# A change to a kernel

A Trainium2 kernel in Tile. Each change is traced through the code before it is run; then its result is given, and at the end why.

## The inputs

From the reference program:

~~~python
D_MODEL = 1024
BATCH = 1
SEQ = 512
DEPTH = 2
DEC_BATCH = 8
DEC_SEQ = 8
PAST_LEN = 2048
PAGE_SIZE = 128
N_A_LAYERS = DEPTH // 2
N_B_LAYERS = DEPTH - N_A_LAYERS
EXPAND = 2
D_INNER = EXPAND * D_MODEL
A_HEAD_K = 128
A_HEADS = D_INNER // A_HEAD_K
A_HEAD_V = D_INNER // A_HEADS
A_CHUNK = 32
B_HEAD_DIM = 64
B_HEADS = D_INNER // B_HEAD_DIM
B_KV_HEADS = B_HEADS // 8
B_GROUP = B_HEADS // B_KV_HEADS
WINDOW = 128
KV_WIDTH = 2 * B_KV_HEADS * B_HEAD_DIM
EPS = 1e-6
F32 = jnp.float32
kernel_name = 'yoco_hgrn2_swa_sink_step'
_drawn_inputs = setup_inputs
def setup_inputs(seed: int = 0) -> dict:
    key = jax.random.key(seed)
    ks = jax.random.split(key, 17)
    nrm = lambda k, shape, s=1.0: s * jax.random.normal(k, shape, F32)
    wb = min(WINDOW, PAST_LEN)
    return {
        'x_prompt': nrm(ks[0], (BATCH, SEQ, D_MODEL)),
        'x_sample': nrm(ks[1], (DEC_BATCH, DEC_SEQ, D_MODEL)),
        'state_hgrn': nrm(ks[2], (N_A_LAYERS, DEC_BATCH, A_HEADS, A_HEAD_K, A_HEAD_V), 0.3),
        'cache_kv_window': nrm(ks[3], (DEC_BATCH, wb, 2, B_KV_HEADS, B_HEAD_DIM)),
        'w_in_a': nrm(ks[4], (N_A_LAYERS, D_MODEL, 4 * D_INNER), D_MODEL ** -0.5),
        'w_out_a': nrm(ks[5], (N_A_LAYERS, D_INNER, D_MODEL), D_INNER ** -0.5),
        'norm_a': 1.0 + nrm(ks[6], (N_A_LAYERS, D_MODEL), 0.02),
        'onorm_a': 1.0 + nrm(ks[7], (N_A_LAYERS, A_HEAD_V), 0.02),
        'lower_bounds_a': 1.0 + nrm(ks[8], (N_A_LAYERS, D_INNER), 0.5),
        'norm_kv': 1.0 + nrm(ks[9], (D_MODEL,), 0.02),
        'w_kv': nrm(ks[10], (D_MODEL, KV_WIDTH), D_MODEL ** -0.5),
        'w_in_b': nrm(ks[11], (N_B_LAYERS, D_MODEL, 2 * D_INNER), D_MODEL ** -0.5),
        'w_out_b': nrm(ks[12], (N_B_LAYERS, D_INNER, D_MODEL), D_INNER ** -0.5),
        'norm_b': 1.0 + nrm(ks[13], (N_B_LAYERS, D_MODEL), 0.02),
        'sinks_b': nrm(ks[14], (N_B_LAYERS, B_HEADS)),
        'norm_f': 1.0 + nrm(ks[15], (D_MODEL,), 0.02),
    }
def setup_inputs(seed=0):
    import zlib
    import numpy as np
    out = dict(_drawn_inputs(seed))
    spreads = {}
    factors = {'state_hgrn': 2.936,
     'onorm_a': 5.14,
     'norm_kv': 2.845,
     'norm_b': 8.0,
     'sinks_b': 7.788,
     'norm_f': 2.846}
    for name, (base, spread) in spreads.items():
        noise = np.random.default_rng([zlib.crc32(name.encode()), seed]).standard_normal(out[name].shape)
        drawn = base * np.exp(spread * noise) if base else spread * noise
        out[name] = jnp.asarray(drawn.astype(out[name].dtype))
    for name, factor in factors.items():
        out[name] = (out[name] * factor).astype(out[name].dtype)
    return out
~~~

## The kernel

This version passes the check below. Parts that the changes do not touch are left out, as marked.

~~~python
import itertools
import math
from contextlib import ExitStack
import concourse.bass as bass
import concourse.tile as tile
from concourse import mybir
from concourse._compat import with_exitstack
from concourse.masks import make_identity
F32 = mybir.dt.float32
F32R = mybir.dt.float32r
I32 = mybir.dt.int32
U8 = mybir.dt.uint8
# ... lines 13 to 15 left out
P = 128
D = 1024
KT = D // P
LP = 512
DB = 8
DL = 8
LS = DB * DL
T = LP + LS
HN = T // 2
DI = 2048
NH = 16
NC = LP // P
NHB = 32
HD = 64
NG = 4
EPS = 1e-6
NEG = -1e30
CLAMP = 20.0
# ... lines 34 to 41 stand in the diff
SUM_POOL = (1, 2, 3, 4, 5)
FILL = 2
# ... lines 44 to 51 stand in the diff
    a = t if isinstance(t, bass.AP) else t[:, :]
    pd = a.ap[0]
    return bass.AP(
        tensor=a.tensor,
        offset=a.offset + p0 * pd[0] + off,
        ap=[[pd[0], pd[1] if np_ is None else np_]] + [list(d) for d in dims],
    )
@with_exitstack
# ... lines 60 to 84 left out
):
    nc = tc.nc
    act, dve, pool, pe, sp = nc.scalar, nc.vector, nc.gpsimd, nc.tensor, nc.sync
    act.preload_act_table_set("natural_log_exp_and_others")
    cst = ctx.enter_context(tc.tile_pool(name="cst", bufs=1))
    wts = ctx.enter_context(tc.tile_pool(name="wts", bufs=2))
    res = ctx.enter_context(tc.tile_pool(name="res", bufs=1))
    pactx = ctx.enter_context(ExitStack())
    ps = {
        "m": pactx.enter_context(tc.tile_pool(name="psm", bufs=2, space=PSUM)),
        "x": pactx.enter_context(tc.tile_pool(name="psx", bufs=4, space=PSUM)),
    }
    def misc(name):
        return ps["x"].tile([P, 512], F32, tag="x", name=name)
    def main(name):
        return ps["m"].tile([P, 2, 512], F32, tag="m", name=name)
    def half(name):
        return ps["m"].tile([P, 512], F32, tag="m", name=name)
    def early(by=EARLY):
        return tc.high_priority(offset=by)
    ident = cst.tile([P, P], F32, name="ident")
# ... lines 106 to 138 left out
    ):
        sp.dma_start(vecs[row : row + n, :], ap)
        vcol[name] = (row, n)
        row += n
    pv = misc("pv")
    pe.transpose(pv[:, :64], vecs, ident[:64, :64])
# ... lines 145 to 147 left out
        r, _ = vcol[name]
        return vT[:, r + i : r + i + 1]
    hT = res.tile([P, KT, T], F32, name="hT")
    xhi = res.tile([P, KT, T], F32R, name="xhi")
    xlo = res.tile([P, KT, T], F32R, name="xlo")
    def split_weights(src, name, parts=None):
        n = src.shape[1] * src.shape[2]
        raw = wts.tile([P, 1024], F32, tag="raw", name=f"raw_{name}", bufs=3)
# ... lines 156 to 176 stand in the diff
            for k in kts:
                for j in js:
                    pe.matmul(
                        pm[:, j, :HN],
                        w[:, k * width + c0 : k * width + c0 + P],
                        x(k, j),
                        start=n == 0 and k == kts[0],
                        stop=n == 2 and k == kts[-1],
                    )
            if n < 2:
                yield
    def merged(steps, chunks, ns, nc_):
        done = k = 0
        for ask in steps:
            k += ask is None
            while done * ns < k * nc_ or done < (ask or 0):
                next(chunks, None)
                done += 1
        for _ in chunks:
            pass
    def xview(t):
        return lambda k, j: t[:, k, j * HN : (j + 1) * HN]
    def ps2(pm):
        return pm[:, :, :HN]
    def s2(t):
        return t.rearrange("p (j n) -> p j n", j=2)
    ssq = cst.tile([P, 5], F32, name="ssq")
    for i in range(5):
        n = P if i < 4 else LS
# ... lines 206 to 208 left out
        if i in SQ_DVE:
            dve.tensor_tensor_reduce(junk[:n], xts[i][:n], xts[i][:n], 1.0, 0.0, ALU.mult, ALU.add, accum_out=q)
        else:
            act.activation(junk[:n], xts[i][:n], AF.Square, accum_out=q)
        act.activation(q, q, AF.Ln, bias=eps_c[:n], scale=1.0 / D)
        act.activation(q, q, AF.Exp, scale=-0.5)
# ... lines 215 to 226 left out
    def residual(i):
# ... lines 228 to 230 left out
        for c in range(2):
            pt = misc(f"pr{i}_{c}").rearrange("p (k t) -> p k t", k=4)[:, :, :n]
# ... lines 233 to 256 left out
    si = cst.tile([P, P], I32, name="si")
    ti = cst.tile([P, P], I32, name="ti")
    pool.iota(si, [[0, P]], base=0, channel_multiplier=1)
    pool.iota(ti, [[1, P]], base=0, channel_multiplier=0)
    m_hi = cst.tile([P, P], F32, name="m_hi")
    levels = {hh: cst.tile([P, P], U8, name=f"m{hh}u") for hh in (8, 0)}
    with tc.tile_pool(name="mtp", bufs=1) as mtp:
# ... lines 264 to 279 left out
    pool.iota(bi, [[0, 4]], base=0, channel_multiplier=1)
# ... lines 281 to 284 left out
    def out_product(w_out, k0, ogs):
        nk = len(ogs)
        wd = 256 if nk > 2 else 512
        for mc in range(D // wd):
            src = w_out[0, k0 * P : (k0 + nk) * P, mc * wd : (mc + 1) * wd].rearrange("(k p) c -> p k c", p=P)
            whi, wlo = split_weights(src, f"o{k0}_{mc}")
            for c in range(wd // P):
                m = mc * (wd // P) + c
                pm = main(f"po{k0}_{m}")
                for _ in product(
# ... lines 295 to 299 left out
                    width=wd,
                    c0=c * P,
# ... lines 302 to 308 left out
    def out_scaled(w_out, k0, ogs, gname, one):
        nk = len(ogs)
        wd = 256 if nk > 2 else 512
        for mc in range(D // wd):
            src = w_out[0, k0 * P : (k0 + nk) * P, mc * wd : (mc + 1) * wd].rearrange("(k p) c -> p k c", p=P)
# ... lines 314 to 341 left out
    def out_last(w_out, k0, ogs, each, between):
        nk = len(ogs)
        wd = 1024 // nk
        ws = []
        for mc in range(nk):
            src = w_out[0, k0 * P : (k0 + nk) * P, mc * wd : (mc + 1) * wd].rearrange("(k p) c -> p k c", p=P)
            parts = [view(x, [[1, 1024]], off=1024 * mc) for x in (xhi[:, 0, :], xlo[:, 0, :])]
            ws.append(split_weights(src, f"o{k0}_{mc}", parts))
        for j in range(2):
            for m in range(KT):
                pm = half(f"pz{k0}_{j}_{m}")
                product_half(pm, *ws[m * P // wd], lambda k: ogs[k], j, wd, m * P % wd, nk)
                h1 = hT[:, m, j * HN : (j + 1) * HN]
                with tc.high_priority(offset=BOOST):
                    dve.tensor_add(h1, h1, pm[:, :HN])
                    each(j, m)
                between(j, m)
# ... lines 359 to 371 left out
        act.activation(rt, rt, AF.Exp, scale=-0.5)
# ... lines 373 to 381 left out
    with ExitStack() as actx:
        wk = actx.enter_context(tc.tile_pool(name="wk", bufs=1))
        ogp = actx.enter_context(tc.tile_pool(name="ogp", bufs=5))
        per = actx.enter_context(tc.tile_pool(name="per", bufs=1))
# ... lines 386 to 388 left out
        dve.memset(view(rmask, [[8, 8], [1, 1]], off=LP), 0.0)
# ... lines 390 to 512 left out
        def head_rec(h, st, outs):
# ... lines 514 to 559 left out
            KL = wk.tile([P, 2, T], F32, tag="KL", name=f"KL{h}", bufs=1)
# ... lines 561 to 634 left out
            ks = wk.tile([P, 2 * P], F32R, tag="ks", name=f"ks{h}", bufs=1)
# ... lines 636 to 676 left out
            po = misc(f"poT{h}")
# ... lines 678 to 683 left out
            rs = wk.tile([P, 5], F32, tag="rs", name=f"rs{h}", bufs=2)
# ... lines 685 to 723 left out
            oh = ogp.tile([P, T], F32R, tag="oh", name=f"oh{h}")
            ol = ogp.tile([P, T], F32R, tag="ol", name=f"ol{h}")
# ... lines 726 to 728 left out
        def woven(steps, chunks, n):
            done = 0
# ... lines 731 to 737 left out
        st = {}
        for _ in head_main(0, st):
            pass
        for h in range(NH):
            nxt, chunks, n = {}, [], 0
            if h % 4 == 0 and h:
                chunks.append(out_product(w_out_a, h - 4, outs))
                outs = []
                n += 8
            if h + 1 < NH:
                chunks.append(head_main(h + 1, nxt))
                n += 12
            else:
                chunks.append(out_product(w_out_a, NH - 4, outs[:FILL]))
                n += 8
            woven(head_rec(h, st, outs), itertools.chain(*chunks), n)
            for i in ((0, 1), (2,), (3,), (4,))[h] if h < 4 else ():
                residual(i)
            st = nxt
        out_scaled(w_out_a, NH - 4 + FILL, outs[FILL:], "norm_kv", tt)
        pactx.close()
        ps["m"] = ctx.enter_context(tc.tile_pool(name="psmb", bufs=PSMB, space=PSUM))
# ... lines 760 to 772 stand in the diff
        for bp in range(1, 4):
            dve.tensor_copy(smask[:, bp, :P], smask[:, 0, :P])
        c7 = tb.tile([P, LS], I32, name="c7")
        cb = tb.tile([P, LS], I32, name="cb")
        pb6 = tb.tile([P, LS], I32, name="pb6")
        fut = tb.tile([P, LS], F32, name="fut")
        dve.tensor_scalar(c7, ti[:, :LS], 7, None, ALU.bitwise_and)
        dve.tensor_scalar(cb, ti[:, :LS], 3, None, ALU.logical_shift_right)
        dve.tensor_scalar(pb6, si[:, :LS], 6, None, ALU.logical_shift_right)
        dve.tensor_tensor(fut, c7, pi7[:, :LS], ALU.is_gt)
        for bp in range(4):
            o = smask[:, bp, P:]
            dve.tensor_tensor(o, cb, pb6, ALU.not_equal)
            dve.tensor_tensor(o, o, fut, ALU.max)
            if bp < 3:
                dve.tensor_scalar(pb6, pb6, 2, None, ALU.add)
        dve.tensor_scalar(smask, smask, NEG, None, ALU.mult)
# ... lines 790 to 797 stand in the diff
        ph8 = per.tile([P, 8], I32, name="ph8")
        dve.tensor_scalar(ph8, si[:, :8], 3, None, ALU.logical_shift_right)
        dve.tensor_scalar(ph8, ph8, 7, None, ALU.bitwise_and)
        dve.tensor_tensor(smk8, ph8, ti[:, :8], ALU.is_equal)
        s8 = per.tile([P, NG, 8], F32, name="s8")
        dve.tensor_tensor(s8, snk.rearrange("p (g h) -> p g h", h=8), view(smk8, [[0, NG], [1, 8]]), ALU.mult)
        dve.tensor_reduce(snr, s8, mybir.AxisListType.X, ALU.add)
        dve.tensor_scalar(nsnr, snr, -1.0, None, ALU.mult)
        ckv = cache_kv_window.rearrange("b s k g d -> s b k (g d)")
        def load_cache(c):
            ck = wts.tile([P, 1024], F32, tag="raw", name=f"ck{c}", bufs=3).rearrange("p (b n) -> p b n", b=DB)
            sp.dma_start(ck, ckv[:, :, 0, c * P : (c + 1) * P])
            cv = per.tile([P, DB, P], F32, tag="cv", name=f"cv{c}", bufs=1)
            sp.dma_start(cv, ckv[:, :, 1, c * P : (c + 1) * P])
            kcT = per.tile([P, DB, P], F32, tag="kcT", name=f"kcT{c}", bufs=1)
            for b2 in range(2):
                pt = misc(f"pkc{c}_{b2}")
                for q in range(4):
# ... lines 816 to 830 stand in the diff
            return xhi[:, k, :], xlo[:, k, :]
        ab = bctx.enter_context(tc.tile_pool(name="ab", bufs=1))
        with tc.tile_pool(name="kvx", bufs=1) as kvx:
            kvo = kvx.tile([P, 512], F32, name="kvo")
            kvs = kvx.tile([LS, 512], F32, name="kvs")
            kvw = [w_kv[:, c * P : (c + 1) * P].rearrange("(k p) c -> p k c", p=P) for c in range(4)]
            kfs = []
            for c0 in range(0, 4, 2):
                ws = [split_weights(kvw[c], f"kv{c}") for c in (c0, c0 + 1)]
                kf = [kvx.tile([P, T], F32, tag=f"kf{c % 2}", name=f"kf{c}", bufs=2) for c in (c0, c0 + 1)]
                for j in range(2):
                    for c in range(2):
                        pm = half(f"pkv{c0 + c}_{j}")
                        product_half(pm, *ws[c], bx, j)
                        if c0 == 0 and c == 0:
                            with tc.high_priority(offset=BOOST):
# ... lines 847 to 857 left out
            for c in range(4):
                kf = kfs[c]
                if c < 2:
                    for gi in range(2):
                        g = 2 * c + gi
                        r0 = slice(64 * gi, 64 * gi + 64)
                        for s in range(2):
                            o0 = slice(64 * s, 64 * s + 64)
                            act.copy(KDh[o0, g, :], kf[r0, :LP])
                        same, other = r0, slice(64 - 64 * gi, 128 - 64 * gi)
                        for o0 in (same, other):
                            dve.tensor_tensor(KDl[o0, g, :], kf[r0, :LP], KDh[r0, g, :].bitcast(F32), ALU.subtract)
                    act.copy(kS[:, c, :], kf[:, LP:])
                    pt = misc(f"pkw{c}")
                    pe.transpose(pt[:, :P], kf[:, LP - P : LP], ident)
                    pe.transpose(pt[:LS, P : 2 * P], kf[:, LP:], ident)
                    dve.tensor_copy(kvo[:, c * P : (c + 1) * P], pt[:, :P])
                    dve.tensor_copy(kvs[:, c * P : (c + 1) * P], pt[:LS, P : 2 * P])
                else:
                    g0 = 2 * (c - 2)
                    pt = misc(f"pvw{c}")
# ... lines 879 to 889 stand in the diff
                    dve.tensor_copy(kvs[:, c * P : (c + 1) * P], pt2[:LS, :P])
            dve.tensor_copy(vS, kvs[:, 256:])
            with tc.issue_after(kfi.ins):
                act.dma_start(co[:, : P - DL, :], ci[:, DL:, :])
            sp.dma_start(kvw_prompt[0].rearrange("s k g d -> s (k g d)"), kvo)
            for bb in range(DB):
                sp.dma_start(co[bb, P - DL :, :], kvs[bb * DL : (bb + 1) * DL, :])
# ... lines 897 to 982 stand in the diff
                nm = f"s{g}_{bp}"
                ps = misc(f"sc{nm}")
                for e in range(2):
                    bb = 2 * bp + e
                    rows = slice(64 * e, 64 * e + 64)
                    q = Qs[gr, bb, :, :].rearrange("p h i -> p (h i)")
                    pe.matmul(ps[rows, :P], q, kcT[gr, bb, :], start=True, stop=True)
                    pe.matmul(ps[rows, P:192], q, kS[gr, g // 2, :], start=True, stop=True)
                Pt = ab.tile([P, 192], F32, tag="Ps", name=f"P{nm}", bufs=2)
                st = ab.tile([P, 4], F32, tag="sts", name=f"st{nm}", bufs=2)
                dve.tensor_tensor_reduce(
                    Pt, ps[:, :192], smask[:, bp, :], 0.125, NEG, ALU.add, ALU.max, accum_out=st[:, 0:1]
                )
                dve.scalar_tensor_tensor(st[:, 0:1], st[:, 0:1], -1.0, nsnr[:, g : g + 1], ALU.mult, ALU.min)
                act.activation(st[:, 1:2], snr[:, g : g + 1], AF.Exp, bias=st[:, 0:1])
                act.activation(Pt, Pt, AF.Exp, bias=st[:, 0:1], accum_out=st[:, 2:3])
# ... lines 999 to 1002 left out
            def second(bp, Pt):
                nm = f"s{g}_{bp}"
                pt = misc(f"pt{nm}")
# ... lines 1006 to 1011 left out
            def third(bp, pT):
                cs = slice(64 * (g % 2), 64 * (g % 2) + 64)
                for e in range(2):
# ... lines 1015 to 1017 left out
                    pe.matmul(
                        o, vS[:, 64 * g : 64 * g + 64], pT[:LS, 1, 64 * e : 64 * e + 64], start=False, stop=True
                    )
            Pts, pTs = {}, {}
            for t in range(6):
                if t < 4:
                    Pts[t] = first(t)
                if 0 <= t - 1 < 4:
                    pTs[t - 1] = second(t - 1, Pts.pop(t - 1))
                yield
                if 0 <= t - 2:
                    third(t - 2, pTs.pop(t - 2))
            oS = ab.tile([P, 4, LS], F32, tag="oS", name=f"oS{g}", bufs=1)
            for par in range(2):
                act.copy(
# ... lines 1033 to 1042 stand in the diff
            hv = [slice(64 * par, 64 * par + 64) for par in range(2)]
            for pr in range(2):
                m = 2 * i + pr
# ... lines 1046 to 1066 stand in the diff
            g, pp = i // 2, i % 2
            for pr in range(2):
                m = 2 * i + pr
                c = DI + m * P
                w = split_weights(w_in_b[0, :, c : c + P].rearrange("(k p) c -> p k c", p=P), f"bg{m}")
                for j in range(2):
                    pm = half(f"pbg{m}_{j}")
                    product_half(pm, *w, bx, j)
                    n = min(HN, LP - j * HN)
                    with early(EARLYB):
                        act.copy(sgt[:, pr, j * HN : j * HN + n], pm[:, :n])
                        if j == 1:
                            dve.tensor_copy(sgS[:, 2 * pp + pr, :], pm[:, n:HN])
                    if j == 1:
                        silu(sgt[:, pr, :], ab.tile([P, LP], F32, tag="lb", name=f"lb{m}", bufs=1))
                        if pp == 1 and pr == 1:
                            silu(sgS, ab.tile([P, 4, LS], F32, tag="oS", name=f"lbs{g}", bufs=1))
                    yield
        def out_halves(w_out, k0, ogs):
            nk = len(ogs)
            for mc in range(2):
                src = w_out[0, k0 * P : (k0 + nk) * P, mc * 512 : (mc + 1) * 512].rearrange("(k p) c -> p k c", p=P)
                w = split_weights(src, f"o{k0}_{mc}")
                for c in range(4):
                    m = 4 * mc + c
                    for j in range(2):
                        pm = half(f"po{k0}_{m}_{j}")
                        product_half(pm, *w, lambda k: ogs[k], j, 512, c * P, nk)
                        h1 = hT[:, m, j * HN : (j + 1) * HN]
                        with early(EARLYB):
                            dve.tensor_add(h1, h1, pm[:, :HN])
                    if c % 2:
                        yield
        def silu(x, l):
            act.activation(l, x, AF.Abs)
            act.activation(l, l, AF.Exp, scale=-1.0)
            act.activation(l, l, AF.Ln, bias=1.0)
            dve.scalar_tensor_tensor(l, x, 0.0, l, ALU.min, ALU.subtract)
            act.activation(l, l, AF.Exp)
            dve.tensor_mul(x, x, l)
        def new_group(g):
# ... lines 1108 to 1172 stand in the diff
        sql, hgl = [
            per.tile([P, DB, P], F32, tag=t, name=n, bufs=1).rearrange("p a b -> p (a b)")[:, :T]
            for t, n in (("cv", "sql"), ("kcT", "hgl"))
        ]
        def rows(i):
            return slice(i * P, i * P + P) if i < 4 else slice(LP, T)
        def turn(i, k):
            if k % 4 == 0:
                pys[i, k // 4] = half(f"py{i}_{k}") if (i, k) == (4, 4) else misc(f"py{i}_{k}")
            n = P if i < 4 else LS
            src = hgl if k == KT - 1 else hT[:, k, :]
            pe.transpose(pys[i, k // 4][:n, k % 4 * P : (k % 4 + 1) * P], src[:, rows(i)], ident)
        def each(j, m):
            r = slice(j * HN, (j + 1) * HN)
            h1 = hT[:, m, r]
# ... lines 1188 to 1190 left out
            else:
                sq = (
                    ab.tile([P, LP], F32, tag="lb", name=f"fsq{j}_{m}", bufs=1)[:, :HN] if m < KT - 1 else sql[:, r]
# ... lines 1194 to 1201 left out
        def finish(j):
# ... lines 1203 to 1214 left out
            for i in tiles[j]:
                n = P if i < 4 else LS
                rc = rtok[:n, i : i + 1]
                yt = (
                    wts.tile([P, D], F32, tag="raw", name=f"yt{i}", bufs=3)
                    if j
                    else ab.tile([P, D], F32, tag="P", name=f"yt{i}", bufs=2)
                )
                act.activation(yt[:n, :512], pys[i, 0][:n, :], AF.Copy, scale=rc)
                dve.tensor_scalar(yt[:n, 512:], pys[i, 1][:n, :], rc, None, ALU.mult)
                sp.dma_start(tokens(i, (y_prompt, y_sample)), yt[:n, :])
        def between(j, m):
            if j and m == LAG0:
                finish(0)
            if j:
                for k in range(m - LAG, (m if m == KT - 1 else m - LAG) + 1):
                    if k >= 0:
                        for i in tiles[1]:
# ... lines 1233 to 1239 stand in the diff
    "state_hgrn",
    "cache_kv_window",
    "w_in_a",
    "w_out_a",
    "norm_a",
    "onorm_a",
    "lower_bounds_a",
    "norm_kv",
    "w_kv",
    "w_in_b",
    "w_out_b",
    "norm_b",
    "sinks_b",
# ... lines 1253 to 1262 left out
def kernel(**inputs):
# ... lines 1264 to 1270 left out
    for name in _INS:
        a = _np.ascontiguousarray(inputs[name])
        arrays[f"in_{name}_dram"] = a
        args.append(nc.dram_tensor(f"in_{name}_dram", a.shape, _mybir.dt.from_np(a.dtype), kind="ExternalInput").ap())
    for i, (shape, dtype) in enumerate(_OUTS):
        dt = _mybir.dt.from_np(_np.dtype(dtype))
        args.append(nc.dram_tensor(f"out_{i}_dram", shape, dt, kind="ExternalOutput").ap())
# ... lines 1278 to 1281 left out
~~~

## The check

Each version is built for the chip and then run in the instruction-level simulator with its race detector on. The run must end, and the outputs must be finite and agree with the reference within bounds. A version can fail by a data race, a semaphore race, a deadlock, NaN or inf, wrong values, a read of memory that it has not written, or a refusal by the build. The simulator fills memory that was never written with NaN and refuses most reads of bytes that still belong to an earlier tile. Tile gives a tile its slot at its first write; tiles of one tag take their slots in the order in which the code first writes them, while other ready work may be reordered; a deadlock over slots is found when the kernel is built.

## Change 1, to the kernel above

~~~diff
--- before.py
+++ after.py
@@ -34,8 +34,11 @@
 SHIFT = 2.0 ** 14
 TINY = 2.0 ** -62
 LO_DVE = 3
+LO_B = 0
+LOB = 'b'
+OL_POOL = False
 EARLY = 100
-EARLYB = 100
+EARLYB = 0
 EARLYI = 400
 BOOST = 800
 SQ_DVE = ()
@@ -44,8 +47,15 @@
 PSMB = 4
 ASK = (3, 4, 5, 6, 7, 8, 10)
 VB = 1
-EXTRA = 3
+EXTRA = 4
 LAG = 2
+W = 192
+STEPS = 150
+SAMPLE = (2, 4, 6, 8, 10, 12)
+ORDER = "g0 q1 g1 q2 g2 o0 q3 g3 o1 q4 g4 o2 q5 g5 o3 q6 g6 o4 q7 g7 o5 o6"
+VD = 1
+LOWB = 1
+GATE_POOL = False
 LAG0 = 1
 NORM_POOL = (3,)
 def view(t, dims, off=0, p0=0, np_=None):
@@ -156,21 +166,23 @@
         sp.dma_start(raw[:, :n].rearrange("p (a c) -> p a c", a=src.shape[1]), src)
         hi, lo = parts or [wts.tile([P, 1024], F32R, tag=t, name=f"{t}_{name}") for t in ("whi", "wlo")]
         act.copy(hi[:, :n], raw[:, :n])
-        c = n * LO_DVE // 8
+        c = n * (LO_B if name[0] in LOB else LO_DVE) // 8
         for eng, r in ((dve, slice(0, c)), (pool, slice(c, n))):
             if r.start < r.stop:
                 eng.tensor_tensor(lo[:, r], raw[:, r], hi[:, r].bitcast(F32), ALU.subtract)
         return hi, lo
-    def product_half(pm, whi, wlo, x, j, width=P, c0=0, nk=KT):
+    def product_cols(pm, whi, wlo, x, c0, c1, width=P, w0=0, nk=KT):
         terms = [(k, w, i) for w, i in ((whi, 0), (whi, 1), (wlo, 0)) for k in range(nk)]
         for n, (k, w, i) in enumerate(terms):
             pe.matmul(
-                pm[:, :HN],
-                w[:, k * width + c0 : k * width + c0 + P],
-                x(k)[i][:, j * HN : (j + 1) * HN],
+                pm[:, : c1 - c0],
+                w[:, k * width + w0 : k * width + w0 + P],
+                x(k)[i][:, c0:c1],
                 start=n == 0,
                 stop=n == len(terms) - 1,
             )
+    def product_half(pm, whi, wlo, x, j, width=P, w0=0, nk=KT):
+        product_cols(pm, whi, wlo, x, j * HN, (j + 1) * HN, width, w0, nk)
     def product(pm, whi, wlo, xh, xl, width=P, c0=0, js=(0, 1), kts=range(KT)):
         kts = list(kts)
         for n, (w, x) in enumerate(((whi, xh), (whi, xl), (wlo, xh))):
@@ -760,13 +772,21 @@
         ps["x"] = ctx.enter_context(tc.tile_pool(name="psxb", bufs=8 - PSMB, space=PSUM))
     with ExitStack() as bctx:
         per = bctx.enter_context(tc.tile_pool(name="perb", bufs=1))
-        amask = per.tile([P, 2, P], F32, name="amask")
-        dve.tensor_tensor(amask[:, 0, :], ti, si, ALU.is_lt)
-        dve.tensor_tensor(amask[:, 1, :], ti, si, ALU.is_gt)
-        dve.tensor_scalar(amask, amask, NEG, None, ALU.mult)
+        amask = per.tile([P, W], F32, name="amask")
         smask = per.tile([P, 4, 192], F32, name="smask")
         tmpb = tc.tile_pool(name="tmpb", bufs=1)
         tb = tmpb.__enter__()
+        jx = tb.tile([P, W], I32, name="jx")
+        ix = tb.tile([P, W], I32, name="ix")
+        far = tb.tile([P, W], F32, name="far")
+        pool.iota(jx, [[1, W]], base=0, channel_multiplier=0)
+        pool.iota(ix, [[0, W]], base=0, channel_multiplier=1)
+        dve.tensor_scalar(ix, ix, 63, None, ALU.bitwise_and)
+        dve.tensor_tensor(amask, jx, ix, ALU.is_lt)
+        dve.tensor_scalar(ix, ix, P, None, ALU.add)
+        dve.tensor_tensor(far, jx, ix, ALU.is_gt)
+        dve.tensor_tensor(amask, amask, far, ALU.max)
+        dve.tensor_scalar(amask, amask, NEG, None, ALU.mult)
         pi7 = tb.tile([P, P], I32, name="pi7")
         dve.tensor_scalar(pi7, si, 7, None, ALU.bitwise_and)
         dve.tensor_tensor(smask[:, 0, :P], ti, pi7, ALU.is_lt)
@@ -790,8 +810,12 @@
         tmpb.__exit__(None, None, None)
         snk = per.tile([P, NHB], F32, name="snk")
         sp.dma_start(snk, bass.AP(tensor=sinks_b.tensor, offset=sinks_b.offset, ap=[[0, P], [1, NHB]]))
-        nsnk = per.tile([P, NHB], F32, name="nsnk")
-        dve.tensor_scalar(nsnk, snk, -1.0, None, ALU.mult)
+        snk2 = per.tile([P, NH], F32, name="snk2")
+        for par in range(2):
+            src = bass.AP(tensor=sinks_b.tensor, offset=sinks_b.offset + par, ap=[[0, 64], [2, NH]])
+            sp.dma_start(snk2[64 * par : 64 * par + 64, :], src)
+        nsnk2 = per.tile([P, NH], F32, name="nsnk2")
+        dve.tensor_scalar(nsnk2, snk2, -1.0, None, ALU.mult)
         snr = per.tile([P, NG], F32, name="snr")
         nsnr = per.tile([P, NG], F32, name="nsnr")
         smk8 = per.tile([P, 8], F32, name="smk8")
@@ -816,15 +840,12 @@
                     pe.transpose(pt[:, q * P : (q + 1) * P], ck[:, b2 * 4 + q, :], ident)
                 act.copy(kcT[:, 4 * b2 : 4 * b2 + 4, :], pt.rearrange("p (b s) -> p b s", b=4))
             return kcT, cv
-        cache = load_cache(0)
+        caches = [load_cache(0)]
         ci = cache_kv_window.rearrange("b s k g d -> b s (k g d)")
         co = kvw_sample.rearrange("b s k g d -> b s (k g d)")
         KDh = per.tile([P, NG, LP], F32R, name="KDh")
         KDl = per.tile([P, NG, LP], F32R, name="KDl")
-        Vh = per.tile([P, NC, 576], F32R, name="Vh")
-        Vl = per.tile([P, NC, 576], F32R, name="Vl")
-        for t in (Vh, Vl):
-            pool.memset(t.bitcast(F32), 0.0)
+        Vc = per.tile([P, NC, NG, P], F32R, name="Vc")
         kS = per.tile([P, 2, LS], F32, name="kS")
         vS = per.tile([LS, 256], F32, name="vS")
         def bx(k):
@@ -879,11 +900,9 @@
                     for n in range(NC):
                         pe.transpose(pt[:, n * P : (n + 1) * P], kf[:, n * P : (n + 1) * P], ident)
                     pt4 = pt.rearrange("p (n g d) -> p n g d", n=NC, g=2)
-                    for gi in range(2):
-                        act.copy(Vh[:, :, (g0 + gi) * P + 64 : (g0 + gi + 1) * P], pt4[:, :, gi, :])
-                        dve.tensor_tensor(
-                            Vl[:, :, (g0 + gi) * P + 64 : (g0 + gi + 1) * P], pt4[:, :, gi, :], Vh[:, :, (g0 + gi) * P + 64 : (g0 + gi + 1) * P].bitcast(F32), ALU.subtract
-                        )
+                    hi = Vc[:, :, g0 : g0 + 2, :64]
+                    act.copy(hi, pt4)
+                    dve.tensor_tensor(Vc[:, :, g0 : g0 + 2, 64:], pt4, hi.bitcast(F32), ALU.subtract)
                     dve.tensor_copy(kvo[:, c * P : (c + 1) * P], pt[:, 3 * P :])
                     pt2 = misc(f"pvs{c}")
                     pe.transpose(pt2[:LS, :P], kf[:, LP:], ident)
@@ -897,86 +916,98 @@
         ogp = bctx.enter_context(tc.tile_pool(name="ogb", bufs=4))
         def scores(g, pp, n, QS, Ps):
             nm = f"{g}_{pp}_{n}"
-            k0 = 1 if n == 0 else 0
-            Pt = ab.tile([P, 4, 2, P], F32, tag="P", name=f"P{nm}", bufs=2)
+            Pt = ab.tile([P, 2, 2, W], F32, tag="P", name=f"P{nm}", bufs=2)
             Ps[n] = Pt
             st = ab.tile([P, 16], F32, tag="st", name=f"st{nm}", bufs=3)
+            k0 = [P, 64] if n == 0 else [0, 0]
             for pr in range(2):
-                sc = misc(f"sc{nm}_{pr}").rearrange("p (h b s) -> p h b s", h=2, b=2)
-                for par in range(2):
-                    a = pr * 2 + par
-                    o = sc[:, par, k0:, :]
-                    ks = slice((n - 1 + k0) * P, (n + 1) * P)
-                    lt = QS[pr][par][:, n * P : (n + 1) * P]
-                    pe.matmul(o, lt, KDh[:, g, ks], start=True, stop=False)
-                    pe.matmul(o, lt, KDl[:, g, ks], start=False, stop=True)
-                for par in range(2):
-                    a = pr * 2 + par
-                    o = sc[:, par, k0:, :]
+                sc = misc(f"sc{nm}_{pr}")[:, : 2 * W].rearrange("p (h s) -> p h s", h=2)
+                for hf in range(2):
+                    t0 = n * P + 64 * hf
+                    ks = slice(t0 - P + k0[hf], t0 + 64)
+                    for q, kk in enumerate((KDh, KDl)):
+                        pe.matmul(
+                            sc[:, hf, k0[hf] :], QS[pr][:, 2 * n + hf, :], kk[:, g, ks], start=q == 0, stop=q == 1
+                        )
+                for hf in range(2):
                     dve.tensor_tensor_reduce(
-                        Pt[:, a, k0:, :],
-                        o,
-                        amask[:, k0:, :],
+                        Pt[:, pr, hf, k0[hf] :],
+                        sc[:, hf, k0[hf] :],
+                        amask[:, k0[hf] :],
                         0.125,
                         NEG,
                         ALU.add,
                         ALU.max,
-                        accum_out=st[:, a : a + 1],
+                        accum_out=st[:, 2 * pr + hf : 2 * pr + hf + 1],
                     )
                 yield
-            hs = slice(8 * g + 4 * pp, 8 * g + 4 * pp + 4)
-            mx, es, sm = st[:, 0:4], st[:, 4:8], st[:, 8:12]
-            dve.scalar_tensor_tensor(mx, mx, -1.0, nsnk[:, hs], ALU.mult, ALU.min)
-            dve.tensor_add(es, snk[:, hs], mx)
+            m0 = 4 * g + 2 * pp
+            mx, es, sm = [st[:, 4 * i : 4 * i + 4] for i in range(3)]
+            def by_pairs(t):
+                return view(t, [[1, 2], [0, 2]], off=m0)
+            def two(t):
+                return t.rearrange("p (a b) -> p a b", a=2)
+            dve.scalar_tensor_tensor(two(mx), two(mx), -1.0, by_pairs(nsnk2), ALU.mult, ALU.min)
+            dve.tensor_tensor(two(es), two(mx), by_pairs(snk2), ALU.add)
             act.activation(es, es, AF.Exp)
             for a in range(4):
-                act.activation(
-                    Pt[:, a, k0:, :],
-                    Pt[:, a, k0:, :],
-                    AF.Exp,
-                    bias=st[:, a : a + 1],
-                    accum_out=st[:, 8 + a : 9 + a],
-                )
+                x = Pt[:, a // 2, a % 2, k0[a % 2] :]
+                act.activation(x, x, AF.Exp, bias=st[:, a : a + 1], accum_out=st[:, 8 + a : 9 + a])
             dve.tensor_add(sm, sm, es)
             dve.reciprocal(sm, sm)
             for a in range(4):
-                dve.tensor_scalar(Pt[:, a, k0:, :], Pt[:, a, k0:, :], st[:, 8 + a : 9 + a], None, ALU.mult)
+                x = Pt[:, a // 2, a % 2, k0[a % 2] :]
+                dve.tensor_scalar(x, x, st[:, 8 + a : 9 + a], None, ALU.mult)
         def turned(g, pp, n, Pt):
             nm = f"{g}_{pp}_{n}"
-            k0 = 1 if n == 0 else 0
-            parts = []
-            for kb in range(k0, 2):
-                pt = misc(f"ptr{nm}_{kb}")
-                for a in range(4):
-                    pr, par = a // 2, a % 2
-                    c0 = (par * 2 + pr) * P
-                    pe.transpose(pt[:, c0 : c0 + P], Pt[:, a, kb, :], ident)
-                ph = ab.tile([P, 512], F32R, tag="ph", name=f"ph{nm}_{kb}", bufs=2)
-                pl = ab.tile([P, 512], F32R, tag="pl", name=f"pl{nm}_{kb}", bufs=2)
-                act.copy(ph, pt)
-                dve.tensor_tensor(pl, pt, ph.bitcast(F32), ALU.subtract)
-                parts.append((kb, ph, pl))
-            return parts
-        def weighted(g, pp, n, parts, sgt):
+            P2 = Pt.rearrange("p a h s -> p a (h s)")
+            own = range(1 if n == 0 else 0, 2)
+            pt = misc(f"ptr{nm}")
+            pm = misc(f"ptm{nm}")
+            for pr in range(2):
+                for i in own:
+                    pe.transpose(pt[:, i * 256 + pr * P : i * 256 + pr * P + P], P2[:, pr, i * 256 : i * 256 + P], ident)
+            w = 64 * len(own)
+            for pr in range(2):
+                pe.transpose(pm[:w, pr * P : (pr + 1) * P], P2[:, pr, P : P + w], ident)
+            r = slice(256 * own[0], 512)
+            ph = ab.tile([P, 512], F32R, tag="ph", name=f"ph{nm}", bufs=2)
+            pl = ab.tile([P, 512], F32R, tag="pl", name=f"pl{nm}", bufs=2)
+            act.copy(ph[:, r], pt[:, r])
+            dve.tensor_tensor(pl[:, r], pt[:, r], ph[:, r].bitcast(F32), ALU.subtract)
+            pk = ab.tile([P, 2, 256], F32R, tag="pk", name=f"pk{nm}", bufs=2)
+            for i in range(len(own)):
+                o = slice(64 * i, 64 * i + 64)
+                act.copy(pk[o, i, :], pm[o, :256])
+            for i in range(len(own)):
+                o, u = slice(64 * i, 64 * i + 64), slice(64 - 64 * i, 128 - 64 * i)
+                dve.tensor_tensor(pk[u, i, :], pm[o, :256], pk[o, i, :].bitcast(F32), ALU.subtract)
+            return ph, pl, pk
+        def weighted(g, pp, n, parts, sgt, Vd):
             nm = f"{g}_{pp}_{n}"
-            k0 = 1 if n == 0 else 0
+            ph, pl, pk = parts
             pav = misc(f"pav{nm}")
-            for kb, ph, pl in parts:
-                blk = n - 1 + kb
-                for par in range(2):
-                    cols = slice(g * P + 64 - 64 * par, g * P + 192 - 64 * par)
-                    rs = slice(par * 256, par * 256 + 256)
-                    for q, (v, p_) in enumerate(((Vh, ph), (Vl, ph), (Vh, pl))):
-                        pe.matmul(
-                            pav[:, :256],
-                            v[:, blk, cols],
-                            p_[:, rs],
-                            start=kb == k0 and par == 0 and q == 0,
-                            stop=kb == 1 and par == 1 and q == 2,
-                        )
+            for hf in range(2):
+                blk = n - 1 + hf
+                r = slice(256 * hf, 256 * hf + 256)
+                terms = []
+                if blk >= 0:
+                    terms = [(Vc[:, blk, g, :], ph[:, r]), (Vc[:, blk, g, :], pl[:, r])]
+                if n - hf >= 0:
+                    terms.append((Vd[:, hf, n - hf, :], pk[:, hf, :]))
+                for q, (v, p_) in enumerate(terms):
+                    pe.matmul(pav[:, r], v, p_, start=q == 0, stop=q == len(terms) - 1)
+            low = ab.tile([64, 512], F32, tag="low", name=f"low{nm}", bufs=LOWB)
+            act.copy(low, pav[64:, :])
+            o = ab.tile([P, 2, P], F32, tag="ao", name=f"ao{nm}", bufs=LOWB)
+            for par in range(2):
+                a, b = [view(x, [[P, 2], [256, 2], [1, 64]], off=64 * par) for x in (pav[:64, :], low[:, :])]
+                dve.tensor_tensor(
+                    o[64 * par : 64 * par + 64, :, :].rearrange("p a (h q) -> p a h q", h=2), a, b, ALU.add
+                )
             r = slice(n * P, (n + 1) * P)
-            dve.tensor_mul(sgt[:, :, r], pav[:, :256].rearrange("p (a t) -> p a t", a=2), sgt[:, :, r])
-        def attend_sample(g, heads, Qs, sgS, kcT, cv):
+            (pool if GATE_POOL else dve).tensor_tensor(sgt[:, :, r], o, sgt[:, :, r], ALU.mult)
+        def attend_sample(g, heads, Qs, sgS, kcT, cv, gated):
             gr = slice(64 * (g % 2), 64 * (g % 2) + 64)
             po = misc(f"pso{g}")
             def first(bp):
@@ -1033,10 +1064,15 @@
                     oS[64 * par : 64 * par + 64, :, :].rearrange("p m (b i) -> p m b i", i=8),
                     view(po[:64, :], [[16, 4], [64, 8], [1, 8]], off=8 * par),
                 )
+            yield gated
             dve.tensor_mul(oS, oS, sgS)
-            for q, (oh, ol) in enumerate(heads[4 * g : 4 * g + 4]):
-                act.copy(oh[:, LP:], oS[:, q, :])
-                dve.tensor_tensor(ol[:, LP:], oS[:, q, :], oh[:, LP:].bitcast(F32), ALU.subtract)
+            new[g] = oS
+            for pr in range(2):
+                sample_part(g, pr, *heads[4 * g + pr])
+        new = {}
+        def sample_part(g, m, oh, ol):
+            act.copy(oh[:, LP:], new[g][:, m, :])
+            dve.tensor_tensor(ol[:, LP:], new[g][:, m, :], oh[:, LP:].bitcast(F32), ALU.subtract)
         def queries(i, Qs, QS):
             g, pp = i // 2, i % 2
             gr = slice(64 * (g % 2), 64 * (g % 2) + 64)
@@ -1046,21 +1082,24 @@
                 w = split_weights(w_in_b[0, :, m * P : (m + 1) * P].rearrange("(k p) c -> p k c", p=P), f"bq{m}")
                 for j in range(2):
                     pm = half(f"pbq{m}_{j}")
-                    product_half(pm, *w, bx, j)
-                    n = min(HN, LP - j * HN)
-                    cs = slice(j * HN, j * HN + n)
-                    Q = QS[pr]
+                    c0, c1 = ((0, 256), (256, T))[j]
+                    product_cols(pm, *w, bx, c0, c1)
+                    n = 256
+                    Q = QS[pr][:, 4 * j : 4 * j + 4, :].rearrange("p b (a q) -> p a b q", a=2)
+                    pq = pm[:, :n].rearrange("p (b q) -> p b q", b=4)
                     with early(EARLYB):
                         for par in range(2):
-                            act.copy(Q[par][hv[par], cs], pm[hv[par], :n])
+                            act.copy(Q[hv[par], par, :, :], pq[hv[par]])
                         for par in range(2):
                             a, o = hv[par], hv[1 - par]
-                            dve.tensor_tensor(Q[par][o, cs], pm[a, :n], Q[par][a, cs].bitcast(F32), ALU.subtract)
+                            dve.tensor_tensor(
+                                Q[o, par, :, :], pq[a], Q[a, par, :, :].bitcast(F32), ALU.subtract
+                            )
                         if j == 1:
                             for par in range(2):
                                 dve.tensor_copy(
                                     Qs[gr, :, 4 * pp + 2 * pr + par, :],
-                                    pm[hv[par], n:HN].rearrange("p (b i) -> p b i", i=8),
+                                    pm[hv[par], n : n + LS].rearrange("p (b i) -> p b i", i=8),
                                 )
                     yield
         def gates(i, sgS, sgt):
@@ -1108,65 +1147,84 @@
             Qs = ab.tile([P, DB, 8, DL], F32, tag="Qs", name=f"Qs{g}", bufs=2)
             sgS = ab.tile([P, 4, LS], F32, tag="sgS", name=f"sgS{g}", bufs=2)
             return Qs, sgS
-        def attention(g, pp, QS, sgt):
-            Ps, ts = {}, {}
-            for t in range(NC + 2):
-                if t < NC:
-                    yield from scores(g, pp, t, QS, Ps)
-                if t == 2:
-                    yield 4
-                if 0 <= t - 2:
-                    weighted(g, pp, t - 2, ts.pop(t - 2), sgt)
-                    yield
-                if 0 <= t - 1 < NC:
-                    ts[t - 1] = turned(g, pp, t - 1, Ps.pop(t - 1))
-                    yield
+        def twice(g):
+            Vd = ab.tile([P, 2, NC, P], F32R, tag="Vd", name=f"Vd{g}", bufs=VD)
+            for i in range(2):
+                src = Vc[64 * i : 64 * i + 64, :, g, :].bitcast(F32)
+                for o in range(2):
+                    pool.tensor_copy(Vd[64 * o : 64 * o + 64, i, :, :], src)
+            return Vd
+        made, spun = [], []
+        def attention(i, ends):
+            g, pp = i // 2, i % 2
+            yield ends["q", i]
+            for n in range(NC):
+                Ps = {}
+                yield from scores(g, pp, n, Qn[i], Ps)
+                if n == 2:
+                    yield ends["g", i]
+                yield from behind()
+                made.append((i, n, Ps[n]))
+        def behind():
+            if spun:
+                k, b, parts = spun.pop()
+                weighted(k // 2, k % 2, b, parts, sgts[k], Vd[k // 2])
+                if b == NC - 1:
+                    heads.extend(split_out(k, sgts[k]))
+                    if k % 2 and k + 1 < n_units:
+                        Vd.append(twice(k // 2 + 1))
+                yield
+            if made:
+                k, b, Pt = made.pop()
+                spun.append((k, b, turned(k // 2, k % 2, b, Pt)))
+                yield
         def split_out(i, sgt):
             out = []
             for pr in range(2):
                 oh, ol = [ogp.tile([P, T], F32R, tag=t, name=f"{t}b{i}_{pr}") for t in ("oh", "ol")]
                 act.copy(oh[:, :LP], sgt[:, pr, :])
-                dve.tensor_tensor(ol[:, :LP], sgt[:, pr, :], oh[:, :LP].bitcast(F32), ALU.subtract)
+                (pool if OL_POOL else dve).tensor_tensor(ol[:, :LP], sgt[:, pr, :], oh[:, :LP].bitcast(F32), ALU.subtract)
                 out.append((oh, ol))
+                if i % 2:
+                    sample_part(i // 2, 2 + pr, oh, ol)
             return out
         def new_queries(i):
             return [
-                [ab.tile([P, LP], F32R, tag=f"QS{pr}{par}", name=f"QS{i}_{pr}{par}", bufs=2) for par in range(2)]
-                for pr in range(2)
+                ab.tile([P, 2 * NC, P], F32R, tag=f"QS{pr}", name=f"QS{i}_{pr}", bufs=2) for pr in range(2)
             ]
         n_units = 2 * NG
-        grps = [new_group(0)]
-        Qn = new_queries(0)
-        heads = []
-        for _ in queries(0, grps[0][0], Qn):
+        grps, Qn, sgts, heads, Vd = [], {}, {}, [], [twice(0)]
+        def steps(ends):
+            for i in range(n_units):
+                late = iter(())
+                if i % 2:
+                    late = attend_sample(i // 2, heads, *grps[i // 2], *caches[-1], ends["g", i])
+                for n, ask in enumerate(attention(i, ends)):
+                    yield ask
+                    if n in SAMPLE:
+                        yield from itertools.islice(late, 1)
+                yield from late
+                if i == 4:
+                    caches.append(load_cache(1))
+            for _ in range(2):
+                yield from behind()
+        def part(kind, i):
+            if kind == "q":
+                if i % 2 == 0:
+                    grps.append(new_group(i // 2))
+                Qn[i] = new_queries(i)
+                yield from queries(i, grps[i // 2][0], Qn[i])
+            elif kind == "g":
+                sgts[i] = ab.tile([P, 2, LP], F32, tag="sgt", name=f"sgt{i}", bufs=2)
+                yield from gates(i, grps[i // 2][1], sgts[i])
+            else:
+                yield from out_halves(w_out_b, 2 * i, heads[2 * i : 2 * i + 2])
+        order = [tuple((x[0], int(x[1]))) for x in ORDER.split()]
+        ends = {p: 4 * n + 4 for n, p in enumerate(order)}
+        ends["q", 0] = 0
+        for _ in part("q", 0):
             pass
-        late = ()
-        for i in range(n_units):
-            g, pp = i // 2, i % 2
-            Q, sgt = Qn, ab.tile([P, 2, LP], F32, tag="sgt", name=f"sgt{i}", bufs=2)
-            chunks = [gates(i, grps[g][1], sgt)]
-            if i + 1 < n_units:
-                if pp == 1:
-                    grps.append(new_group(g + 1))
-                Qn = new_queries(i + 1)
-                chunks.append(queries(i + 1, grps[(i + 1) // 2][0], Qn))
-            if i >= 2:
-                chunks.append(out_halves(w_out_b, 2 * (i - 2), heads[2 * (i - 2) : 2 * (i - 2) + 2]))
-            steps = [late, attention(g, pp, Q, sgt)]
-            ns = 16
-            if pp == 1:
-                late = attend_sample(g, heads, *grps[g], *cache)
-                n = EXTRA if i + 1 < n_units else 6
-                steps.append(itertools.islice(late, n))
-                ns += n
-            elif g:
-                ns += 6 - EXTRA
-            merged(itertools.chain(*steps), itertools.chain(*chunks), ns, 4 * len(chunks))
-            heads += split_out(i, sgt)
-            if i == 4:
-                cache = load_cache(1)
-        for _ in late:
-            pass
+        merged(steps(ends), itertools.chain(*[part(*p) for p in order]), STEPS, 4 * len(order))
         rtok = ab.tile([P, 8], F32, name="rtok")
         tiles = {0: (0, 1), 1: (2, 3, 4)}
         pys = {}
@@ -1233,7 +1291,7 @@
                             turn(i, k)
             if j and m == KT - 1:
                 finish(1)
-        out_last(w_out_b, 4 * NG - 4, heads[4 * NG - 4 :], each, between)
+        out_last(w_out_b, 4 * NG - 2, heads[4 * NG - 2 :], each, between)
 _INS = [
     "x_prompt",
     "x_sample",
~~~

### Trace

1. The diff, hunk by hunk.
 - Constants: `W = 192`, `STEPS = 150`, `SAMPLE`, `ORDER`, `LO_B = 0`, `VD = 1`, `LOWB = 1`.
 - `split_weights`: names beginning with `b` put the whole low part on pool. `product_half` now wraps `product_cols`.
 - Masks: `amask` becomes [P,192], built from temporaries `jx`, `ix`, `far`. `snk2`/`nsnk2` are loaded per 64-partition half.
 - Cache and values: `caches` is a list. `Vc` [P,4,4,128] replaces `Vh`/`Vl`.
 - `scores`, `turned`, `weighted`: 64-query halves; tags P, ph, pl, pk, low, ao; PSUM tag x.
 - `attend_sample`: yields `gated`, then writes `oh[:, LP:]` through `sample_part`.
 - `queries`: tile `QS` [P,8,128], columns 0:256 and 256:576.
 - Driver: `twice`, `attention`, `behind`, `steps`, `part`, and one `merged` call.
 - `out_last`: starts at row tile 14 with two heads.

2. Window mask. Query q of a half starts at t0, and column j is key t0-128+j. Masked: `jx < ix`, and `jx > ix + 128`. The old code masked previous-block keys with ti < si and own-block keys with ti > si, the same distance limits 0 to 128. Rows use p & 63, matching two stacked heads of 64 queries. Equal.

3. Scores, n=0: `k0 = [128, 64]`. hf=0 takes keys 0:64 into columns 128:192; hf=1 takes keys 0:128 into columns 64:192. At n=2, hf=1, keys are 192:384 into columns 0:192. The bank uses 384 of 512 fp32. Does the hf=1 `start` damage hf=0? It clears bits, not data (the Trainium skill's PSUM page), and the hf=0 group has already ended. No damage.

4. Queries: high part at `Q[hv[par], par]`, low part at the other 64 partitions. `KDh` and `KDl` hold the key on both halves, so the contraction gives (hi+lo)·k. The j=1 product has 320 columns: 256 prompt and 64 sample, `pm[hv[par], n : n + LS]`. Shapes agree.

5. Transposes. Flattened, hf=0 is 0:192 and hf=1 is 192:384. Full blocks lie at 0:128 and 256:384; the two half blocks at 128:256. For n=0, only 256:384 and 128:192 are read, both written. `pk[o, i]` holds the high part and `pk[u, i]` the low part, against `Vd` with the value on both halves. In `weighted`, hf=0 pairs block n-1 with `Vd[:, 0, n]`, hf=1 pairs block n with `Vd[:, 1, n-1]`; n=0 drops the two absent terms. The low product at partitions 64: is moved by `low` and added. Each VectorE add has one PSUM input. Consistent.

6. Space. `Vh`+`Vl` were 18432 bytes per partition, `Vc` is 8192: minus 10240. Added: `Vd` 4096, `pk` 4096, `low` 2048, `ao` 1024: plus 11264. `QS` is unchanged at 16384. The persistent growth is about 1 KiB, too small to carry a verdict without the full total.

7. Driver counts. `ORDER` has 22 parts of four yields each (queries 2x2, gates 2x2, out_halves 2x2), so `nc_` = 88 and `ns` = 150. `merged` advances a chunk while `done * 150 < k * 88`, where k counts the None yields. Calls 1-4 are g0, 5-8 q1, 9-12 g1, 13-16 q2, 17-20 g2, 21-24 o0; o6 is calls 85-88.

8. Slot order. Unit 0 gives 8 None yields from `scores` and 0+1+2+2 from `behind`: 13. Every later unit gives 8+8 = 16, and an odd unit adds six from `attend_sample`. So units end at k = 13, 35, 51, 73, 89, 111, 127, 149. `sgt2` is first written at call 17, which needs k = 28, while `split_out(0)` runs near k = 22. QS for q2 needs k = 21, unit 0 being over at 13. `oh` of unit 2 is made near k = 60, o0 having ended at k = 40. These slots show no cycle.

9. Who writes what o0 reads? `part("o", 0)` takes `heads[0:2]`, and `out_halves` runs `product_half(pm, *w, lambda k: ogs[k], j, ...)` for j = 0 and 1 before its first yield. j=1 reads columns 288:576 of `oh` and `ol`. Columns 0:512 come from `split_out(0)`, at k = 22. Columns 512:576 come only from `for pr in range(2): sample_part(g, pr, *heads[4 * g + pr])`, at the end of `attend_sample(0)`.

10. When does that end come? In unit 1 the `attention` generator yields 18 items: indices 0 and 11 are asks, the rest None. `SAMPLE` takes one item of `late` after indices 2, 4, 6, 8, 10 and 12, which uses up the six bare yields for t = 0..5. `third(3)`, the `oS` copies, `yield gated` and `sample_part` remain, reached only at `yield from late`, after index 17. At index 17, k = 13+16+6 = 35.

11. Does a chunk of o0 start at index 17? At k = 34, 34*88 = 2992, and done = 20 gives 3000: no. At k = 35, 3080 > 3000, so call 21 runs there. It emits matmuls over `oh[:, 288:576]` before the generator resumes into `yield from late`. Could an ask hold it back? Asks only push `done` upward; `ends["g", 1]` is 12 and comes afterwards. Nothing delays o0 until the sample columns exist.

12. The same test on the other even parts. o2 starts at call 45: 44*150/88 = 75, and 75*88 equals 6600 so the strict test waits for k = 76, after unit 3's end at 73. o4 starts at call 69, k = 116, after 111. o6 starts at call 85, 84*150/88 = 143.2, so k = 144, before unit 7's end at 149: heads 12 and 13 again lack columns 512:576. Odd parts get them inside `split_out`; o1 starts at k = 55, after about 41.

13. Would Tile order the read behind the later write? Dependencies follow traced accesses in program order. The later `sample_part` write becomes a write after the read, not its source. `oh` and `ol` are fresh `ogp` tiles with only `[:, :LP]` written, so those 64 columns are never-written bytes or an earlier tile's bytes.

14. Remaining places: `out_last` with nk = 2 gives wd = 512, two weights of 1024 columns, heads 14 and 15, complete after the final `behind` calls. `twice(g+1)` is emitted after the last `weighted` of group g, so one `Vd` slot suffices.

15. Weighing: the o0 and o6 reads of unwritten sample columns follow from fixed counts in the emission order, so they hold on every schedule; o0 is met first. No build refusal or slot cycle was found ahead of it. The forecast is a read of memory not written by its tile.

Verdict before the run: it reads memory that it has not written, or goes out of bounds (chance of passing: 5 in 100).

### Result

The version read memory that it had not written, or went out of bounds.

~~~text
RuntimeError: Attempt to read data for sbuf tensor ohb0_0_10033 (id: 1051) accessed memory that's potentially conflicting with
  - ol12_7173 (line 737, id: 755)
  - kvs_8726 (line 856, id: 933)
~~~

## Trying a fix

Steps 9 to 12 found this fault: `ohb0_0` is head 0's high part, and the bytes under its unwritten sample columns still belong to `ol12` and `kvs`. `STEPS = 150` sets the pace. Pacing must put call 21 after k = 35 and call 85 after k = 149.

~~~diff
--- before.py
+++ after.py
@@ -51,5 +51,5 @@
 LAG = 2
 W = 192
-STEPS = 150
+STEPS = 158
 SAMPLE = (2, 4, 6, 8, 10, 12)
 ORDER = "g0 q1 g1 q2 g2 o0 q3 g3 o1 q4 g4 o2 q5 g5 o3 q6 g6 o4 q7 g7 o5 o6"
~~~

At 158, 20*158 = 3160 exceeds 35*88 = 3080, so o0 starts at k = 36; 84*158 = 13272 exceeds 149*88 = 13112, so o6 starts at k = 151. No ask forces either earlier. Slower chunks risk the four `oh` slots: o5 ends at k = 150, before `split_out(7)` after k = 151. The margins are one step, and a wrong value hidden by the stop remains possible. Chance of passing: 77 in 100.

The patched version passed the check.

The run confirms that the recounted pace emits o0 and o6 after their sample writes; the patched version was not run on a chip. The patch cures the fault and gives up some of the interleaving of chunks with steps. "The margins are one step" holds for o0, 36 against 35; o6 has two, 151 against 149. Order still rests on counts, so a changed `ORDER` or `SAMPLE` needs a new recount.

## Why change 1 failed

The rule, from the code and the message: for most reads, a tile's bytes must be written, in program order, before they are read; Tile makes no earlier read wait for a later write. Before the change, `steps = [late, attention(g, pp, Q, sgt)]` put the rest of the sample work first, and `out_halves` stood last among the chunks. A chip would be harmed by the code's own order: stale bytes enter the sample columns of `hT`.

The trace in hindsight. The forecast was right. Steps 9 to 11 decided it, and their counts recount as given. Step 11 is wrong that `ends["g", 1]` only comes afterwards: `attention` also yields it at index 11, at k = 28, where 17 calls are already done, so it forces nothing. Step 1 is wrong that `nsnk2` is loaded: `dve.tensor_scalar(nsnk2, snk2, -1.0, None, ALU.mult)` computes it, which does not touch the forecast.

The second place, o6 in step 12, recounts too, but no run shows it alone: o0 fails first, and the patched version moves both starts with one constant. The message settles step 13's open alternative for `ohb0_0`: the bytes belonged to earlier tiles. The failing version was built and reached the read, so its build met no slot cycle; the pass shows that at the new pace no fault beside o0 and o6 was left for the check to find. The runs do not settle the full space total of step 6 exactly, but show that the build accepted it.

To carry over. When a change paces consumers by a step count instead of a dependency, compute for each consumer the step at which it is emitted and compare it with the last of the writes that fill the bytes it reads, including a tile's tail columns that a different generator fills.
